# A change to a kernel

A Trainium2 kernel in raw Bass. Each change is traced through the code before it is run; then its result is given, and at the end why.

## The inputs

From the reference program:

~~~python
D_MODEL = 1024
BATCH = 1
SEQ = 1024
DEPTH = 1
DEC_BATCH = 8
DEC_SEQ = 4
PAST_LEN = 256
PAGE_SIZE = 128
N_META = 16
ATT_WIDTH = D_MODEL // 2
POOL_WIDTH = D_MODEL - ATT_WIDTH
N_ATT_HEADS = 4
HEAD_DIM = ATT_WIDTH // N_ATT_HEADS
QK_DIM = HEAD_DIM // 2
ROPE_DIM = QK_DIM // 4
ROPE_THETA = 500000.0
POOL_WINDOWS = (2, 4, 8, 16)
N_POOL_GROUPS = len(POOL_WINDOWS)
POOL_GROUP_DIM = POOL_WIDTH // N_POOL_GROUPS
POOL_STATE = max(POOL_WINDOWS) - 1
IN_WIDTH = 3 * ATT_WIDTH + POOL_WIDTH
N_KEYS = 128
N_EXPERTS = N_KEYS * N_KEYS
PEER_HEADS = 8
PEER_QDIM = 256
PEER_HALF = PEER_QDIM // 2
PEER_TOPK = 16
PEER_BLOCK = 128
Q_BLOCK = 128
EPS = 1e-6
NEG = -1e30
kernel_name = 'hymba_diffattn_pool_peer_step'
_drawn_inputs = setup_inputs
def setup_inputs(seed: int = 0) -> dict:
    key = jax.random.key(seed)
    ks = jax.random.split(key, 26)
    f32 = jnp.float32
    n_pages = PAST_LEN // PAGE_SIZE
    n_pool = (DEC_BATCH * n_pages * 5) // 4
    nrm = lambda k, s, sc: jax.random.normal(k, s, f32) * sc
    gain = lambda k, s: 1.0 + 0.05 * jax.random.normal(k, s, f32)
    perm = jax.random.permutation(ks[5], n_pool)[:DEC_BATCH * n_pages]
    return {
        'x_prompt': nrm(ks[0], (BATCH, SEQ, D_MODEL), 1.0),
        'x_sample': nrm(ks[1], (DEC_BATCH, DEC_SEQ, D_MODEL), 1.0),
        'cache_k': nrm(ks[2], (DEPTH, n_pool, PAGE_SIZE, N_ATT_HEADS, 2 * QK_DIM), 1.0),
        'cache_v': nrm(ks[3], (DEPTH, n_pool, PAGE_SIZE, N_ATT_HEADS, HEAD_DIM), 1.0),
        'state_pool': nrm(ks[4], (DEPTH, DEC_BATCH, POOL_STATE, POOL_WIDTH), 1.0),
        'page_table': perm.reshape(DEC_BATCH, n_pages).astype(jnp.int32),
        'meta_tokens': nrm(ks[6], (N_META, D_MODEL), 1.0),
        'norm1_g': gain(ks[7], (DEPTH, D_MODEL)),
        'w_in': nrm(ks[8], (DEPTH, D_MODEL, IN_WIDTH), D_MODEL ** -0.5),
        'q_norm_g': gain(ks[9], (DEPTH, QK_DIM)),
        'k_norm_g': gain(ks[10], (DEPTH, QK_DIM)),
        'lambda_q1': nrm(ks[11], (DEPTH, QK_DIM), 0.1),
        'lambda_k1': nrm(ks[12], (DEPTH, QK_DIM), 0.1),
        'lambda_q2': nrm(ks[13], (DEPTH, QK_DIM), 0.1),
        'lambda_k2': nrm(ks[14], (DEPTH, QK_DIM), 0.1),
        'subln_g': gain(ks[15], (DEPTH, HEAD_DIM)),
        'w_pool': nrm(ks[16], (DEPTH, N_POOL_GROUPS, POOL_GROUP_DIM, POOL_GROUP_DIM), POOL_GROUP_DIM ** -0.5),
        'b_pool': nrm(ks[17], (DEPTH, N_POOL_GROUPS, POOL_GROUP_DIM), 0.02),
        'pool_scale': gain(ks[18], (DEPTH, POOL_WIDTH)),
        'w_out': nrm(ks[19], (DEPTH, D_MODEL, D_MODEL), D_MODEL ** -0.5),
        'norm2_g': gain(ks[20], (DEPTH, D_MODEL)),
        'w_query': nrm(ks[21], (DEPTH, D_MODEL, PEER_HEADS * PEER_QDIM), D_MODEL ** -0.5),
        'sub_keys': nrm(ks[22], (DEPTH, PEER_HEADS, 2, N_KEYS, PEER_HALF), PEER_HALF ** -0.5),
        'w_u': nrm(ks[23], (DEPTH, N_EXPERTS, D_MODEL), D_MODEL ** -0.5),
        'w_v': nrm(ks[24], (DEPTH, N_EXPERTS, D_MODEL), 0.3),
    }
def setup_inputs(seed=0):
    import zlib
    import numpy as np
    out = dict(_drawn_inputs(seed))
    spreads = {}
    factors = {'b_pool': 3.407}
    for name, (base, spread) in spreads.items():
        noise = np.random.default_rng([zlib.crc32(name.encode()), seed]).standard_normal(out[name].shape)
        drawn = base * np.exp(spread * noise) if base else spread * noise
        out[name] = __import__('jax').numpy.asarray(drawn.astype(out[name].dtype))
    for name, factor in factors.items():
        out[name] = (out[name] * factor).astype(out[name].dtype)
    return out
~~~

## The kernel

This version passes the check below. Parts that the changes do not touch are left out, as marked.

~~~python
import math
from contextlib import ExitStack
import concourse.bass as bass
from concourse import mybir
import numpy as np
F32 = mybir.dt.float32
BF16 = mybir.dt.bfloat16
I32 = mybir.dt.int32
U32 = mybir.dt.uint32
ALU = mybir.AluOpType
ACT = mybir.ActivationFunctionType
AX = mybir.AxisListType
P = 128
D = 1024
DC = D // P
# ... lines 16 to 20 left out
INW = 3 * ATT + 512
META = 16
SEQ = 1024
SEQS = 8
NEW = 4
PAST = 256
# ... lines 27 to 29 left out
LAST = TILES - 1
TAIL = META + SEQ - LAST * P
ROWS8 = TAIL + SEQS * NEW
KEYS = LAST * P
KTW = KEYS + ROWS8
WINDOWS = (2, 4, 8, 16)
STATE = 15
PH = 8
NK = 128
TOPK = 16
GROUPS = 2 * PH
# ... lines 41 to 47 left out
SW = PAST + ROWS8
FOLD = 64
ROWSF = FOLD + ROWS8
TOPU = 10
# ... lines 52 to 56 left out
class Plan:
# ... lines 58 to 61 left out
    sample_out = sample0 + samplew * SEQS // GRP
# ... lines 63 to 65 left out
    x1 = project + 2 * DC
# ... lines 67 to 69 left out
    take = (route + DC, route + 2 * DC, route + 3 * DC, route + 4 * DC)
    top = take[0] + 1
    gate = top + 4 * TOPU
# ... lines 73 to 80 left out
    def __call__(self, sem, more=1):
# ... lines 82 to 84 left out
        for sem, n in self.count.items():
            self.eng.sem_inc(sem, -n)
        self.count = {}
def build(nc, x, xT, g1T, w_in, gqk, cs, mt, mst, state, w_pool, b_poolT, scaleT, wqT, skT, g2T, g2b, lams,
          rows01, w_out, subT, mask, mext, msam, ktc, vc, pages, wuv, iota,
          y_all, k_all, v_all, p_last, state_old):
    with ExitStack() as ctx:
# ... lines 92 to 95 left out
        def sem(name):
            return ctx.enter_context(nc.semaphore(name))
        sam_dram = nc.dram_tensor("sam_dram", [P, ATT], F32).ap()
        qp_dram = nc.dram_tensor("qp_dram", [TILES, P, 1024], F32).ap()
        big1 = sb("big1", 16384)
        big2 = sb("big2", 16384)
        KT = sb("KT", HEADS * KTW)
        V = sb("V", TILES * ATT)
        work = sb("work", 4096)
        h2c = sb("h2c", D)
        g2w = sb("g2w", D)
        maskw = sb("maskw", 512)
        qpw = sb("qpw", 1024)
        slot5 = sb("slot5", 2 * D)
        ext = sb("ext", 2 * ROWS8 + P)
        emask = sb("emask", ROWS8)
        ident = sb("ident", P)
        fold_id = sb("fold_id", ROWS8)
        diag = sb("diag", SLOTS * P)
        idx_n = sb("idx_n", PICKS, I32)
        idx_c = sb("idx_c", PICKS, I32)
        gate_n = sb("gate_n", PICKS)
        gate_c = sb("gate_c", PICKS)
        dots = sb("dots", SLOTS)
        gel = sb("gel", SLOTS)
        amp = sb("amp", SLOTS)
# ... lines 122 to 128 stand in the diff
        att = maskw
        w_route = big2[:, :].rearrange("p (c n) -> p c n", c=DC)
        KT3 = KT[:, :].rearrange("p (h n) -> p h n", h=HEADS)
        V3 = V[:, :].rearrange("p (t n) -> p t n", t=TILES)
        def part(lo, n):
            return big2[:, lo:lo + n]
        hxT = [part(0, 1024), part(1024, 1024)]
        hx = [part(2048, 1024), part(3072, 1024)]
        hqk = [part(4096, 1024), part(5120, 1024)]
        hsq = part(6144, 1024)
        hgqk = part(7168, 1024)
        hp = [part(8192, 512), part(8704, 512)]
        hdT = part(9216, 512)
        hqp = [part(9728, 1024), part(10752, 1024)]
        hmt = [part(11776, 1024), part(12800, 1024)]
        hcs = [part(13824, ROPE), part(13840, ROPE)]
        hwp = part(13856, 512)
        hst = part(14368, 512)
        hmst = part(14880, 512)
        hrope = part(15392, 512)
        hg1 = part(15904, DC)
        e0, e1, aT, x1n = (work[:, a:a + 1024] for a in (0, 1024, 2048, 3072))
        scores = work[:, 0:2048].rearrange("p (g n) -> p g n", g=GROUPS)
        cand = work[:, 0:2048].rearrange("p (h n) -> p h n", h=PH)
        onehot = work[:, 0:2048].rearrange("p (h k j) -> p h k j", h=PH, k=TOPK)
        skT_sb = work[:, 0:2048].rearrange("p (j n) -> p j n", j=GROUPS)
        qT = qpw[:, 0:512].rearrange("p (h n) -> p h n", h=HEADS)
        pyT = qpw[:, 512:1024].rearrange("p (g n) -> p g n", g=HEADS)
        sv = qpw[:, 0:256].rearrange("p (g k) -> p g k", g=GROUPS)
        si = qpw[:, 256:512].bitcast(U32).rearrange("p (g k) -> p g k", g=GROUPS)
        sif = qpw[:, 512:768].rearrange("p (g k) -> p g k", g=GROUPS)
# ... lines 160 to 164 left out
        sam = big1[:, 8192:16384]
# ... lines 166 to 169 left out
        msam_sb = [sam[:, 3008 + SW * g:3008 + SW * (g + 1)] for g in range(SEQS // GRP)]
# ... lines 171 to 189 left out
        Y = pb("Y", 1024)
        S0 = pb("S0", 1024)
        S1 = pb("S1", 1024)
        T = pb("T", 512)
        O = pb("O", 512)
        S = [S0, S1]
        zbank = [Y[:, 0:512], Y[:, 512:1024], S0[:, 0:512], S0[:, 512:1024]]
# ... lines 197 to 200 left out
        pe_own, act_own, dve_own, pool_own = sem("pe_own"), sem("act_own"), sem("dve_own"), sem("pool_own")
        c_w_in = [sem(f"c_w_in{c}") for c in range(DC)]
# ... lines 203 to 205 left out
        c_pe = sem("c_pe")
        c_sp = sem("c_sp")
        ident_pe, ident_act = sem("ident_pe"), sem("ident_act")
        eps_ready = sem("eps_ready")
        p0_ready = sem("p0_ready")
        x_in = [sem("x_in0"), sem("x_in1")]
        xT_in = [sem("xT_in0"), sem("xT_in1")]
        mt_in = [sem("mt_in0"), sem("mt_in1")]
        cs_in = [sem("cs_in0"), sem("cs_in1")]
        in_free = sem("in_free")
        xg_ready = sem("xg_ready")
        z_ready = sem("z_ready")
        z_free = sem("z_free")
        sq_ready = sem("sq_ready")
        r1_ready = sem("r1_ready")
        qk_raw = sem("qk_raw")
        ss16_ready, rs16_ready = sem("ss16_ready"), sem("rs16_ready")
        qk_ready = sem("qk_ready")
        k_store = sem("k_store")
        v_store = sem("v_store")
        qp_store = sem("qp_store")
        stored = sem("stored")
        qk_free = sem("qk_free")
        p_ready = sem("p_ready")
        qTp_ready, qTp_free = sem("qTp_ready"), sem("qTp_free")
# ... lines 231 to 238 stand in the diff
        folded = sem("folded")
        route_w = sem("route_w")
        wo_in, wo_ready = sem("wo_in"), sem("wo_ready")
        lam_ready, lam_done = sem("lam_ready"), sem("lam_done")
        a_over = sem("a_over")
        x1n_free = sem("x1n_free")
        mask_in = sem("mask_in")
        qp_in = sem("qp_in")
        x1_in = sem("x1_in")
        s_free = sem("s_free")
        s_ready = sem("s_ready")
        nm_ready, exp_ready = sem("nm_ready"), sem("exp_ready")
        a_ready, a_used = sem("a_ready"), sem("a_used")
        t_free, t_ready = sem("t_free"), sem("t_ready")
        t_evac = sem("t_evac")
        o_ready, o_free = sem("o_ready"), sem("o_free")
        att_raw = sem("att_raw")
        ss4_ready, rs4_ready = sem("ss4_ready"), sem("rs4_ready")
        att_ready = sem("att_ready")
        proj_ready = sem("proj_ready")
        x1_ready, x1_sq = sem("x1_ready"), sem("x1_sq")
# ... lines 260 to 282 left out
        def tile_rows(t):
            return P if not isinstance(t, int) or t < LAST else ROWS8
        @block.sync
        def _(sp):
            n = Counter(sp)
            def head_load(t, par):
                sp.wait_ge(in_free, n(in_free))
                sp.dma_start(hxT[par], xT[t]).then_inc(xT_in[par], 16)
                sp.dma_start(hx[par], x[t]).then_inc(x_in[par], 16)
                sp.dma_start(hcs[par], cs[t]).then_inc(cs_in[par], 16)
                sp.dma_start(hmt[par], mt[t]).then_inc(mt_in[par], 16)
            def head_store(t, par):
                r = tile_rows(t)
                sp.wait_ge(k_store, n(k_store))
                sp.dma_start(k_all[t][0:r, :], hqk[par][0:r, 512:1024]).then_inc(stored, 16)
                sp.wait_ge(v_store, n(v_store))
                sp.dma_start(v_all[t][0:r, :], V3[0:r, t, :]).then_inc(stored, 16)
                if r < P:
                    sp.dma_start(p_last, hp[par][0:r, :]).then_inc(stored, 16)
                sp.wait_ge(qp_store, n(qp_store, 2))
                sp.dma_start(qp_dram[t], hqp[par]).then_inc(stored, 16)
                sp.wait_ge(stored, n(stored, 64 if r < P else 48))
                sp.sem_inc(qk_free, 1)
# ... lines 306 to 313 stand in the diff
                    sp.dma_start(g2c, g2T).then_inc(c_dve, 16)
                    sp.dma_start(subc, subT).then_inc(c_dve, 16)
                    sp.dma_start(r01, rows01).then_inc(c_dve, 16)
                    sp.dma_start(emask[:, :], mext).then_inc(c_dve, 16)
# ... lines 318 to 328 stand in the diff
            n.settle()
            with sp.Fori(0, LAST // 2) as j:
                head_load(2 * j + 1, 1)
                head_store(2 * j, 0)
# ... lines 333 to 345 stand in the diff
                sp.dma_start(qpw[:, :], qp_dram[t]).then_inc(qp_in, 16)
            def x_load(t):
                sp.wait_ge(x1n_free, n(x1n_free))
                sp.dma_start(x1n, x[t]).then_inc(x1_in, 16)
            def sample_load():
                for g in range(SEQS // GRP):
                    sp.dma_start(msam_sb[g], msam[g]).then_inc(sam_in, 16)
                sp.dma_start(sam_q.rearrange("p h n -> p (h n)"), qp_dram[LAST][:, 0:512]).then_inc(sam_in, 16)
                for i in range(2 * SEQS):
                    g, what, b = i // (2 * GRP), (ktc, vc)[i // GRP % 2], i % GRP
                    sp.wait_ge(kv_free, n(kv_free))
                    for j in range(PAGES):
                        at = (GRP * g + b) * PAGES + j
                        page = sp.value_load(pt[0:1, at:at + 1], min_val=0, max_val=ktc.shape[0] - 1)
                        sp.dma_start(sam_kv[i % 2][:, j * 512:(j + 1) * 512], what[page]).then_inc(kv_in[i % 2], 16)
                sp.wait_ge(sam_store, n(sam_store))
                sp.dma_start(sam_dram, sam_o).then_inc(stored, 16)
                sp.wait_ge(stored, n(stored, 16))
                sp.sem_inc(sam_stored, 1)
            def y_out(t):
                r = tile_rows(t)
                sp.wait_ge(y_store, n(y_store))
                sp.dma_start(y_all[t][0:r, :], (aT if r == P else e0)[0:r, :]).then_inc(stored, 16)
                sp.wait_ge(stored, n(stored, 16))
# ... lines 370 to 375 stand in the diff
            with sp.Fori(0, LAST - 1) as t:
                x_load(t + 1)
                a_load(t + 2)
                y_out(t)
                n.settle()
            x_load(LAST)
            sp.wait_ge(add_free, n(add_free))
            sp.dma_start(add_o, sam_dram).then_inc(add_in, 16)
            y_out(LAST - 1)
            y_out(LAST)
        @block.gpsimd
        def _(pool):
            n = Counter(pool)
            pool.memset(ident[:, :], 0.0).then_inc(pool_own, 1)
            pool.memset(hp[1], 0.0).then_inc(p0_ready, 1)
            pool.wait_ge(pool_own, n(pool_own))
            pool.affine_select(out=ident[:, :], in_=ident[:, :], compare_op=ALU.not_equal, fill=1.0,
                               base=0, pattern=[[-1, P]], channel_multiplier=1).then_inc(pool_own, 1)
            pool.wait_ge(pool_own, n(pool_own))
            pool.memset(fold_id[:, :], 0.0).then_inc(pool_own, 1)
            pool.wait_ge(pool_own, n(pool_own))
# ... lines 397 to 400 left out
            pool.sem_inc(ident_pe, 1)
# ... lines 402 to 404 left out
            def head(par):
                pool.wait_ge(xT_in[par], n(xT_in[par], 16))
                v = hxT[par].rearrange("p (c n) -> p c n", c=DC)
                pool.tensor_tensor(v, v, hg1.unsqueeze(2).to_broadcast([P, DC, P]), ALU.mult).then_inc(pool_own, 1)
# ... lines 409 to 412 left out
                head(1)
                n.settle()
            head(0)
            pool.sem_inc(head_over, 1)
            n.settle()
            def gather(r, steps):
                for k in range(steps):
                    if k == 0:
                        pool.wait_ge(idx_lo, n(idx_lo))
                    if k == PICKS // 2:
                        pool.wait_ge(idx_hi, n(idx_hi))
                    pool.wait_ge(slot_free[SLOT[k]], n(slot_free[SLOT[k]]))
                    pool.indirect_dma_start(ring[SLOT[k]][0:r, :], None, wuv,
                                            bass.IndirectOffsetOnAxis(ap=idx_c[0:r, k:k + 1], axis=0)
                                            ).then_inc(landed[SLOT[k]], 16)
                n.settle()
            with pool.Fori(0, LAST):
                gather(P, PICKS)
            gather(ROWSF, PICKS // 2)
        @block.tensor
        def _(pe):
# ... lines 434 to 448 stand in the diff
                mm.then_inc(qTp_ready, 1)
                pe.wait_ge(kTp_free, n(kTp_free))
                for h in range(HEADS):
                    mm = pe.transpose(kTp[:, h * P:(h + 1) * P], hqk[par][:, 512 + h * P:512 + (h + 1) * P], ident[:, :])
# ... lines 453 to 458 stand in the diff
                    mm = pe.matmul(dTp[:, s], hp[1 - par][:, s], hmt[par][:, 512 + g * P:512 + (g + 1) * P],
                                   start=False, stop=not last)
                    if last:
                        r = SEQS * STATE
                        mm = pe.matmul(dTp[:, s], hst[0:r, s], hmst[0:r, s], start=False, stop=True)
                mm.then_inc(dTp_ready, 1)
                pe.wait_ge(dT_ready, n(dT_ready))
                pe.wait_ge(py_free, n(py_free))
                for g in range(4):
# ... lines 468 to 478 stand in the diff
            with pe.Fori(1, LAST // 2):
                head(0)
# ... lines 481 to 487 stand in the diff
                if j % 4 == 0:
                    pe.wait_ge(wq_in[j // 4], n(wq_in[j // 4], 16))
                pe.wait_ge(fold_free, n(fold_free))
                bank = S[j % 2]
                for c in range(DC):
                    mm = pe.matmul(bank[:, c * P:(c + 1) * P], wqT_sb[:, j, c * P:(c + 1) * P], skT_sb[:, j, :],
# ... lines 494 to 500 stand in the diff
                c, m = divmod(u, 2)
                r = slice(QK * c, QK * c + QK)
                if h == 0 and u == 0:
                    pe.wait_ge(qp_in, n(qp_in, 16))
                if u == 0:
                    pe.wait_ge(s_free, n(s_free))
                mm = pe.matmul(S[c][:, m * 512:(m + 1) * 512], qT[r, h, :], KT3[r, h, m * 512:(m + 1) * 512],
                               start=True, stop=True)
                if m == 1 and not last:
                    mm.then_inc(s_ready, 1)
                if u == 3 and last:
                    pe.wait_ge(t_free, n(t_free))
                    for c in range(2):
                        r = slice(QK * c, QK * c + QK)
                        pe.matmul(T[:, c * ROWS8:(c + 1) * ROWS8], qT[r, h, :], KT3[r, h, KEYS:KTW],
                                  start=True, stop=True).then_inc(pe_own, 1)
                        pe.wait_ge(pe_own, n(pe_own))
                    pe.sem_inc(s_ready, 2)
            def flip(m, last):
                if m == 2:
                    if last:
# ... lines 522 to 527 left out
                for i in range(4):
                    b = 4 * m + i
                    mm = pe.transpose(T[:, i * P:(i + 1) * P], e0[:, b * P:(b + 1) * P], ident[:, :])
                mm.then_inc(t_ready, 1)
            def values(h, u, last):
# ... lines 533 to 537 left out
                for b in (2 * u, 2 * u + 1):
                    mm = pe.matmul(O[:, h * P:(h + 1) * P], aT[:, b * P:(b + 1) * P], V3[:, b, h * P:(h + 1) * P],
                                   start=(b == 0), stop=(b == LAST - 1) and not last, skip_group_check=True)
                if u == 3 and last:
                    mm = pe.matmul(O[:, h * P:(h + 1) * P], exT[0:ROWS8, :], V3[0:ROWS8, LAST, h * P:(h + 1) * P],
                                   start=False, stop=True, skip_group_check=True)
                if u == 3 and h == HEADS - 1:
                    mm.then_inc(o_ready, 1)
            def sample_scores(b):
# ... lines 547 to 549 left out
                for h in range(HEADS):
# ... lines 551 to 553 left out
                    for i in range(PAGES):
                        pe.matmul(sam_s[:, i * P:(i + 1) * P], w, sam_kv[b % 2][:, (i * HEADS + h) * P:(i * HEADS + h + 1) * P],
                                  start=a and i == 0, stop=z, skip_group_check=True)
                    mm = pe.matmul(sam_s[:, PAST:SW], w, KT3[:, h, KEYS:KTW], start=False, stop=z,
                                   skip_group_check=True)
                mm.then_inc(qz_free, 1)
# ... lines 560 to 565 left out
            def sample_values(b):
                pe.wait_ge(qz_ready, n(qz_ready))
                pe.wait_ge(kv_in[b % 2], n(kv_in[b % 2], 32))
                for h in range(HEADS):
                    z = b == SEQS - 1
                    for i in range(PAGES + 1):
# ... lines 572 to 576 left out
                        mm = pe.matmul(sam_y[:, h * P:(h + 1) * P], w, v, start=(b == 0 and h == 0 and i == 0),
                                       stop=z and i == PAGES, skip_group_check=True)
                mm.then_inc(qz_free, 1)
            def flip_att():
                pe.wait_ge(att_ready, n(att_ready))
                pe.wait_ge(t_free, n(t_free))
                for h in range(HEADS):
                    mm = pe.transpose(T[:, h * P:(h + 1) * P], att[:, h * P:(h + 1) * P], ident[:, :])
                mm.then_inc(t_ready, 1)
            def project(u):
# ... lines 587 to 591 left out
                mm = pe.matmul(S0[:, m * 512:(m + 1) * 512], lhs, w_out_sb[:, c, m * 512:(m + 1) * 512],
                               start=(c == 0), stop=(c == DC - 1), skip_group_check=True)
                if u == 2 * DC - 1:
                    mm.then_inc(proj_ready, 1)
            def flip_x1(m):
# ... lines 597 to 599 left out
                for i in range(4):
                    b = 4 * m + i
                    mm = pe.transpose(T[:, i * P:(i + 1) * P], x1n[:, b * P:(b + 1) * P], ident[:, :])
                mm.then_inc(t_ready, 1)
            def route(u):
                q, c = divmod(u, DC)
# ... lines 606 to 608 left out
                mm = pe.matmul(route_bank[q], aT[:, c * P:(c + 1) * P], w_route[:, c, q * 512:(q + 1) * 512],
                               start=(c == 0), stop=(c == DC - 1), skip_group_check=True)
                if c == DC - 1:
                    mm.then_inc(route_ready, 1)
            def a_part(k, last=False, samples=False):
                at = Plan
# ... lines 615 to 621 left out
                if samples:
                    for g in range(SEQS // GRP):
# ... lines 624 to 633 left out
                if at.project <= k < at.project + 2 * DC:
# ... lines 635 to 638 left out
                if at.route <= k < at.route + 4 * DC:
                    route(k - at.route)
            def g_step(k, r, steps):
# ... lines 642 to 646 left out
                for m in range(2):
                    mm = pe.matmul(Y[0:w, m * 512:(m + 1) * 512], diag[0:r, s * P:s * P + w],
                                   ring[s][0:r, D + m * 512:D + (m + 1) * 512],
                                   start=(k == 0), stop=(k == steps - 1), skip_group_check=True)
                mm.then_inc(slot_free[s] if k < steps - 1 else y_ready, 1)
                if k == Plan.residual:
                    for m in range(2):
                        mm = pe.matmul(Y[0:w, m * 512:(m + 1) * 512], ident[:, 0:w], x1n[:, m * 512:(m + 1) * 512],
                                       start=False, stop=False, skip_group_check=True)
                    mm.then_inc(x1n_read, 1)
# ... lines 657 to 667 left out
            for k in range(PICKS // 2):
                g_step(k, ROWSF, PICKS // 2)
        @block.scalar
        def _(act):
            n = Counter(act)
            act.sem_inc(z_free, 4)
            act.sem_inc(qTp_free, 1)
            act.sem_inc(t_free, 1)
            act.sem_inc(o_free, 1)
            act.wait_ge(eps_ready, n(eps_ready))
            n.settle()
            def head(par, t):
                act.wait_ge(x_in[par], n(x_in[par], 16))
                act.activation(hx[par], hx[par], ACT.Square, accum_out=ss1).then_inc(act_own, 1)
                act.wait_ge(act_own, n(act_own))
                act.activation(rs1, ss1, ACT.Sqrt, scale=1.0 / D, bias=eps).then_inc(sq_ready, 1)
                act.wait_ge(r1_ready, n(r1_ready))
                act.wait_ge(qk_free, n(qk_free))
                for q in range(4):
                    act.wait_ge(z_ready, n(z_ready))
                    dst = [hqk[par][:, 0:512], hqk[par][:, 512:1024], V3[:, t, :], hp[par]][q]
# ... lines 689 to 694 stand in the diff
                        act.wait_ge(ss16_ready, n(ss16_ready))
                        act.activation(rs16, ss16, ACT.Sqrt, scale=1.0 / QK, bias=eps).then_inc(rs16_ready, 1)
                act.sem_inc(p_ready, 1)
                act.sem_inc(v_store, 1)
                act.wait_ge(qTp_ready, n(qTp_ready))
                act.activation(hqp[par][:, 0:512], qTp, ACT.Copy).then_inc(act_own, 1)
                act.wait_ge(act_own, n(act_own))
                act.sem_inc(qTp_free, 1)
                act.sem_inc(qp_store, 1)
                act.wait_ge(dTp_ready, n(dTp_ready))
                act.activation(hdT, dTp, ACT.Copy).then_inc(dT_ready, 1)
            with act.Fori(0, LAST // 2) as j:
                head(0, 2 * j)
                head(1, 2 * j + 1)
                n.settle()
            head(0, LAST)
            n.settle()
            act.wait_ge(lam_ready, n(lam_ready))
            act.activation(lamt[:, 2:4], lamt[:, 0:2], ACT.Exp).then_inc(lam_done, 1)
            act.sem_inc(head_over, 1)
            act.wait_ge(ident_act, n(ident_act))
# ... lines 716 to 732 left out
            def a_part(k, last=False, samples=False):
                at = Plan
# ... lines 735 to 744 left out
                if samples:
                    for g in range(SEQS // GRP):
# ... lines 747 to 808 left out
                act.activation(diag[0:r, s * P:s * P + w], (ident if r == P else fold_id)[0:r, 0:w], ACT.Copy,
                               scale=amp[0:r, s:s + 1]).then_inc(diag_ready, 1)
            for k in range(PICKS):
                a_part(k, samples=True)
            n.settle()
            with act.Fori(0, LAST - 1):
                for k in range(PICKS):
                    g_step(k, P)
                    a_part(k)
                n.settle()
            for k in range(PICKS):
                g_step(k, P)
                a_part(k, last=True)
            for k in range(PICKS // 2):
                g_step(k, ROWSF)
        @block.vector
        def _(dve):
            n = Counter(dve)
            dve.memset(eps, EPS).then_inc(dve_own, 1)
            dve.wait_ge(dve_own, n(dve_own))
            dve.sem_inc(eps_ready, 1)
            dve.sem_inc(in_free, 2)
# ... lines 831 to 842 stand in the diff
                                         in1=att[:, i * 128 + QK:(i + 1) * 128], scale=1.0, scalar=0.0,
# ... lines 844 to 849 stand in the diff
                dve.reciprocal(rs1, rs1).then_inc(r1_ready, 1)
                dve.wait_ge(qk_raw, n(qk_raw))
                qk = hqk[par]
                qk3 = qk.rearrange("p (g n) -> p g n", g=16)
                dve.tensor_tensor(hsq, qk, qk, ALU.mult).then_inc(dve_own, 1)
                dve.wait_ge(dve_own, n(dve_own))
                dve.tensor_reduce(ss16, hsq.rearrange("p (g n) -> p g n", g=16), AX.X, ALU.add).then_inc(ss16_ready, 1)
                dve.wait_ge(rs16_ready, n(rs16_ready))
                dve.reciprocal(rs16, rs16).then_inc(dve_own, 1)
                dve.wait_ge(dve_own, n(dve_own))
                dve.tensor_tensor(qk3, qk3, rs16.unsqueeze(2).to_broadcast([P, 16, QK]), ALU.mult)\
                    .then_inc(dve_own, 1)
                dve.wait_ge(dve_own, n(dve_own))
                dve.tensor_tensor(qk, qk, hgqk, ALU.mult).then_inc(dve_own, 1)
                dve.wait_ge(dve_own, n(dve_own))
                dve.wait_ge(cs_in[par], n(cs_in[par], 16))
                a, b = qk3[:, :, 0:HALF], qk3[:, :, HALF:ROPE]
                cos = hcs[par][:, 0:HALF].unsqueeze(1).to_broadcast([P, 16, HALF])
                sin = hcs[par][:, HALF:ROPE].unsqueeze(1).to_broadcast([P, 16, HALF])
                tmp = [hrope[:, i * 128:(i + 1) * 128].rearrange("p (g n) -> p g n", g=16) for i in range(4)]
                for to, u, w in zip(tmp, (a, b, b, a), (cos, sin, cos, sin)):
                    dve.tensor_tensor(to, u, w, ALU.mult).then_inc(dve_own, 1)
                dve.wait_ge(dve_own, n(dve_own, 4))
                dve.tensor_tensor(a, tmp[0], tmp[1], ALU.subtract).then_inc(dve_own, 1)
                dve.tensor_tensor(b, tmp[2], tmp[3], ALU.add).then_inc(dve_own, 1)
                dve.wait_ge(dve_own, n(dve_own, 2))
                dve.sem_inc(qk_ready, 1)
                dve.sem_inc(k_store, 1)
                dve.wait_ge(kTp_ready, n(kTp_ready))
                w = P if not isinstance(t, int) or t < LAST else ROWS8
                dve.tensor_copy(KT3[:, :, bass.ds(t * P, w)],
                                kTp.rearrange("p (h n) -> p h n", h=HEADS)[:, :, 0:w]).then_inc(dve_own, 1)
                dve.wait_ge(dve_own, n(dve_own))
                dve.sem_inc(kTp_free, 1)
                dve.wait_ge(py_ready, n(py_ready))
                for g in range(4):
                    dve.tensor_scalar(hqp[par][:, 512 + g * P:512 + (g + 1) * P], pyp[:, g * P:(g + 1) * P],
# ... lines 887 to 893 stand in the diff
                head(1, 2 * j + 1)
# ... lines 895 to 900 stand in the diff
                                  S[j % 2][:, :].rearrange("p (c n) -> p c n", c=DC),
# ... lines 902 to 907 stand in the diff
            dve.wait_ge(dve_own, n(dve_own))
            dve.tensor_scalar(coef[:, 1:2], lamt[:, 0:1], -LAM_INIT, None, ALU.add).then_inc(dve_own, 1)
            dve.wait_ge(dve_own, n(dve_own))
            dve.memset(coef[:, 0:1], 1.0).then_inc(dve_own, 1)
            dve.tensor_copy(coef[:, 2:3], r01[:, 0:1]).then_inc(dve_own, 1)
            dve.tensor_tensor(coef[:, 3:4], coef[:, 1:2], r01[:, 0:1], ALU.mult).then_inc(dve_own, 1)
            dve.scalar_tensor_tensor(scoef, r01[:, 2:3], coef[:, 1:2], r01[:, 1:2], ALU.mult, ALU.add)\
                .then_inc(dve_own, 1)
            dve.wait_ge(dve_own, n(dve_own, 4))
            dve.wait_ge(wo_in, n(wo_in, 16))
            for c in range(HEADS):
                dve.tensor_scalar(w_out_sb[:, c, :], w_out_sb[:, c, :], subc, 1.0 - LAM_INIT, ALU.mult, ALU.mult)\
                    .then_inc(dve_own, 1)
            dve.wait_ge(dve_own, n(dve_own, HEADS))
            dve.sem_inc(wo_ready, 1)
            n.settle()
            def scale_mask(h, c, last):
                if c == 0:
                    if h == 0:
                        dve.wait_ge(mask_in, n(mask_in, 16))
                    else:
# ... lines 929 to 966 left out
            def sample(k, g, s):
                for i in range(GRP):
                    b = GRP * g + i
                    if k == s + 2 * i:
                        if b == 0:
                            dve.wait_ge(sam_in, n(sam_in, 16 * (SEQS // GRP + 1)))
# ... lines 973 to 1091 left out
            def a_part(k, last=False, samples=False):
                at = Plan
# ... lines 1094 to 1100 left out
                if samples:
                    for g in range(SEQS // GRP):
# ... lines 1103 to 1136 left out
                if at.top <= k < at.top + 4 * TOPU:
                    top_part(*divmod(k - at.top, TOPU))
# ... lines 1139 to 1144 left out
                if k == at.gate + 2:
# ... lines 1146 to 1153 left out
                    dve.sem_inc(a_over, 1)
            def promote_lo(last=False):
                half = slice(0, PICKS // 2)
                dve.tensor_copy(idx_c[:, half], idx_n[:, half]).then_inc(dve_own, 1)
                dve.wait_ge(dve_own, n(dve_own))
                if last:
                    dve.tensor_copy(idx_c[FOLD:ROWSF, half], idx_n[0:ROWS8, PICKS // 2:]).then_inc(dve_own, 1)
                    dve.wait_ge(dve_own, n(dve_own))
                dve.sem_inc(idx_lo, 1)
# ... lines 1163 to 1184 left out
                    dve.sem_inc(dot_ready, 1)
            def finish(r, last_slot):
                dve.wait_ge(y_ready, n(y_ready))
                dve.sem_inc(slot_free[last_slot], 1)
                dve.tensor_copy((aT if r == P else e0)[0:r, :], Y[0:r, :]).then_inc(dve_own, 1)
                dve.wait_ge(dve_own, n(dve_own))
                dve.sem_inc(y_free, 1)
                dve.sem_inc(y_store, 1)
            def g_rest(t, last):
                for k in range(EARLY, PICKS):
                    g_step(t, k, P)
                    if k == Plan.x1n_free:
                        dve.wait_ge(x1n_read, n(x1n_read))
                        dve.sem_inc(x1n_free, 1)
                    a_part(k, last)
                    if k == Plan.promote:
                        promote_lo(last)
            def turn(t, last):
                promote(last)
                for k in range(EARLY):
                    g_step(t, k, ROWSF if last else P)
# ... lines 1206 to 1212 stand in the diff
            n.settle()
            with dve.Fori(0, LAST - 1) as t:
                g_rest(t, False)
                turn(t + 1, False)
                n.settle()
            g_rest(LAST - 1, True)
            turn(LAST, True)
            for k in range(EARLY, PICKS // 2):
                g_step(LAST, k, ROWSF)
            finish(ROWS8, SLOT[PICKS // 2 - 1])
def rotary_table():
    pos = np.zeros(TILES * P)
    pos[:META + SEQ] = np.arange(META + SEQ)
    pos[META + SEQ:LAST * P + ROWS8] = PAST + np.arange(SEQS * NEW) % NEW
    inv = (np.float32(500000.0) ** (-np.arange(0, ROPE, 2, dtype=np.float32) / ROPE)).astype(np.float32)
    ang = (pos.astype(np.float32)[:, None] * inv[None, :]).astype(np.float64)
    return np.concatenate([np.cos(ang), np.sin(ang)], 1).astype(np.float32).reshape(TILES, P, ROPE)
def pool_tables():
    cur = np.zeros((TILES, P, 2, 4, P), np.float32)
    old = np.zeros((SEQS, STATE, 4, P), np.float32)
    for g, w in enumerate(WINDOWS):
# ... lines 1234 to 1239 left out
        for b in range(SEQS):
            for s in range(NEW):
                p = TAIL + NEW * b + s
                for q in range(s - w + 1, s + 1):
                    if q >= 0:
                        cur[LAST, TAIL + NEW * b + q, 0, g, p] += 1.0 / w
                    else:
                        old[b, STATE + q, g, p] += 1.0 / w
                cur[LAST, p, 0, g, p] -= 1
    return cur.reshape(TILES, P, 1024), old.reshape(SEQS * STATE, 512)
def masks(bf16):
# ... lines 1251 to 1257 left out
    sample = np.full((SEQS // GRP, P, SW), NEG, np.float32)
    sample[:, :, :PAST] = 0
    for g in range(SEQS // GRP):
# ... lines 1261 to 1265 left out
def kernel(x_prompt, x_sample, cache_k, cache_v, state_pool, page_table, meta_tokens, norm1_g, w_in,
           q_norm_g, k_norm_g, lambda_q1, lambda_k1, lambda_q2, lambda_k2, subln_g, w_pool, b_pool,
           pool_scale, w_out, norm2_g, w_query, sub_keys, w_u, w_v):
# ... lines 1269 to 1271 left out
    a = {k: np.asarray(v) for k, v in dict(
        x_prompt=x_prompt, x_sample=x_sample, cache_k=cache_k, cache_v=cache_v, state_pool=state_pool,
        page_table=page_table, meta_tokens=meta_tokens, norm1_g=norm1_g, w_in=w_in, q_norm_g=q_norm_g,
        k_norm_g=k_norm_g, lambda_q1=lambda_q1, lambda_k1=lambda_k1, lambda_q2=lambda_q2,
        lambda_k2=lambda_k2, subln_g=subln_g, w_pool=w_pool, b_pool=b_pool, pool_scale=pool_scale,
        w_out=w_out, norm2_g=norm2_g, w_query=w_query, sub_keys=sub_keys, w_u=w_u, w_v=w_v).items()}
# ... lines 1278 to 1284 left out
    mt, mst = pool_tables()
# ... lines 1286 to 1291 left out
    ins = dict(
        x=x,
        xT=x.reshape(TILES, P, DC, P).transpose(0, 3, 2, 1).reshape(TILES, P, D),
        g1T=a["norm1_g"].reshape(DC, P).T,
        w_in=a["w_in"][0].reshape(DC, P, INW),
        gqk=np.concatenate([wide(np.tile(a["q_norm_g"], 8)), wide(np.tile(a["k_norm_g"], 8))], 1),
        cs=rotary_table(), mt=mt, mst=mst,
        state=a["state_pool"][0].reshape(SEQS * STATE, 512),
        w_pool=a["w_pool"][0].transpose(1, 0, 2).reshape(P, 512),
        b_poolT=a["b_pool"][0].T, scaleT=a["pool_scale"].reshape(4, P).T,
        wqT=a["w_query"][0].T.reshape(GROUPS, P, D),
        skT=a["sub_keys"][0].reshape(GROUPS, NK, P).transpose(2, 0, 1),
        g2T=a["norm2_g"].reshape(DC, P).T, g2b=wide(a["norm2_g"]),
        lams=np.concatenate([wide(a[k]) for k in ("lambda_q1", "lambda_k1", "lambda_q2", "lambda_k2")], 1),
        rows01=rows01, w_out=a["w_out"][0], subT=a["subln_g"].reshape(P, 1),
# ... lines 1307 to 1309 left out
        pages=a["page_table"].reshape(1, -1),
# ... lines 1311 to 1313 left out
    outs = dict(y_all=(TILES, P, D), k_all=(TILES, P, 512), v_all=(TILES, P, 512), p_last=(ROWS8, 512),
                state_old=(SEQS, STATE - NEW, 512))
# ... lines 1316 to 1327 left out
    return (y[META:n_p].reshape(1, SEQ, D), y[n_p:n_all].reshape(SEQS, NEW, D),
            k[:n_p].reshape(1, 1, n_p, HEADS, P), v[:n_p].reshape(1, 1, n_p, HEADS, P),
            p_new[TAIL - STATE:TAIL].reshape(1, 1, STATE, 512),
            k[n_p:n_all].reshape(1, SEQS, NEW, HEADS, P), v[n_p:n_all].reshape(1, SEQS, NEW, HEADS, P),
            np.concatenate([res["out_state_old"], p_new[TAIL:].reshape(SEQS, NEW, 512)], 1)[None])
~~~

## The check

Each version is built for the chip and then run in the instruction-level simulator with its race detector on. The run must end, and the outputs must be finite and agree with the reference within bounds. A version can fail by a data race, a semaphore race, a deadlock, NaN or inf, wrong values, a read of memory that it has not written, or a refusal by the build. The simulator fills memory that was never written with NaN and refuses most reads of bytes that still belong to an earlier tile.

## Change 1, to the kernel above

~~~diff
--- before.py
+++ after.py
@@ -122,7 +122,7 @@
         iota16 = sb("iota16", TOPK)
         sm = sb("sm", P)
         pt = sb("pt", SEQS * PAGES, I32)
-        w_in_sb = big1[:, :].rearrange("p (c n) -> p c n", c=DC)
+        w_in_sb = big1[:, :].rearrange("p (q c n) -> p q c n", q=4, c=DC)
         wqT_sb = big1[:, :].rearrange("p (j n) -> p j n", j=GROUPS)
         w_out_sb = big1[:, 0:8192].rearrange("p (c n) -> p c n", c=DC)
         ring = [big1[:, 8192 + 2048 * i:8192 + 2048 * (i + 1)] for i in range(4)] + [slot5[:, :]]
@@ -231,8 +231,7 @@
         kTp_ready, kTp_free = sem("kTp_ready"), sem("kTp_free")
         dTp_ready, dT_ready = sem("dTp_ready"), sem("dT_ready")
         py_ready, py_free = sem("py_ready"), sem("py_free")
-        pe_done = sem("pe_done")
-        head_pe = sem("head_pe")
+        w_in_free = sem("w_in_free")
         head_over = sem("head_over")
         wq_in = [sem(f"wq_in{i}") for i in range(4)]
         fold_ready, fold_free = sem("fold_ready"), sem("fold_free")
@@ -306,8 +305,8 @@
             sp.dma_start(hg1, g1T).then_inc(c_pool, 16)
             head_load(0, 0)
             for c in range(DC):
-                sp.dma_start(w_in_sb[:, c, :], w_in[c]).then_inc(c_w_in[c], 16)
-                if c == 1:
+                sp.dma_start(w_in_sb[:, :, c, :], w_in[c].rearrange("p (q n) -> p q n", q=4)).then_inc(c_w_in[c], 16)
+                if c == 3:
                     sp.dma_start(hgqk, gqk).then_inc(c_dve, 16)
                     sp.dma_start(bpT, b_poolT).then_inc(c_dve, 16)
                     sp.dma_start(scT, scaleT).then_inc(c_dve, 16)
@@ -318,11 +317,11 @@
                     sp.dma_start(att[:, 0:256], lams).then_inc(c_dve, 16)
                     sp.dma_start(g2w[:, :], g2b).then_inc(c_dve, 16)
                     sp.dma_start(iota16[:, :], iota).then_inc(c_dve, 16)
-                    sp.dma_start(hwp, w_pool).then_inc(c_pe, 16)
-                    sp.dma_start(hst[0:SEQS * STATE, :], state).then_inc(c_pe, 16)
-                    sp.dma_start(hmst[0:SEQS * STATE, :], mst).then_inc(c_pe, 16)
-                    sp.dma_start(skT_sb, skT).then_inc(c_pe, 16)
-                    sp.dma_start(pt[0:1, :], pages).then_inc(c_sp, 16)
+            sp.dma_start(hwp, w_pool).then_inc(c_pe, 16)
+            sp.dma_start(hst[0:SEQS * STATE, :], state).then_inc(c_pe, 16)
+            sp.dma_start(hmst[0:SEQS * STATE, :], mst).then_inc(c_pe, 16)
+            sp.dma_start(skT_sb, skT).then_inc(c_pe, 16)
+            sp.dma_start(pt[0:1, :], pages).then_inc(c_sp, 16)
             sp.dma_start(state_old, state.rearrange("(b j) n -> b j n", b=SEQS)[:, NEW:STATE, :]).then_inc(stored, 16)
             sp.wait_ge(stored, n(stored, 16))
             sp.wait_ge(c_sp, n(c_sp, 16))
@@ -333,13 +332,12 @@
                 head_load(2 * j + 2, 0)
                 head_store(2 * j + 1, 1)
                 n.settle()
+            for q in range(4):
+                sp.wait_ge(w_in_free, n(w_in_free))
+                sp.dma_start(wqT_sb[:, 4 * q:4 * q + 4, :], wqT[4 * q:4 * q + 4].rearrange("j p n -> p j n"))\
+                    .then_inc(wq_in[q], 16)
             head_store(LAST, 0)
             sp.sem_inc(head_over, 1)
-            sp.wait_ge(head_pe, n(head_pe))
-            for j in range(0, GROUPS, 4):
-                sp.dma_start(wqT_sb[:, j:j + 4, :], wqT[j:j + 4].rearrange("j p n -> p j n")).then_inc(wq_in[j // 4], 16)
-            sp.wait_ge(folded, n(folded))
-            sp.dma_start(w_out_sb, w_out.rearrange("(c p) n -> p c n", p=P)).then_inc(wo_in, 16)
             def a_load(t):
                 sp.wait_ge(a_over, n(a_over))
                 sp.dma_start(mask_sb, mask[t]).then_inc(mask_in, 16)
@@ -370,6 +368,9 @@
                 sp.sem_inc(y_stored, 1)
             a_load(0)
             x_load(0)
+            sp.wait_ge(folded, n(folded))
+            sp.dma_start(w_out_sb, w_out.rearrange("(c p) n -> p c n", p=P)).then_inc(wo_in, 16)
+            sp.wait_ge(folded, n(folded))
             sample_load()
             a_load(1)
             n.settle()
@@ -434,15 +435,25 @@
             n = Counter(pe)
             def head(par, first=False, last=False):
                 pe.wait_ge(xg_ready, n(xg_ready))
-                for q in range(4):
-                    pe.wait_ge(z_free, n(z_free))
+                if first:
+                    pe.wait_ge(z_free, n(z_free, 4))
                     for c in range(DC):
-                        if first and q == 0:
-                            pe.wait_ge(c_w_in[c], n(c_w_in[c], 16))
-                        mm = pe.matmul(zbank[q], hxT[par][:, c * P:(c + 1) * P],
-                                       w_in_sb[:, c, q * 512:(q + 1) * 512], start=(c == 0), stop=(c == DC - 1))
-                    mm.then_inc(z_ready, 1)
+                        pe.wait_ge(c_w_in[c], n(c_w_in[c], 16))
+                        for q in range(4):
+                            mm = pe.matmul(zbank[q], hxT[par][:, c * P:(c + 1) * P], w_in_sb[:, q, c, :],
+                                           start=(c == 0), stop=(c == DC - 1), skip_group_check=True)
+                            if c == DC - 1:
+                                mm.then_inc(z_ready, 1)
+                else:
+                    for q in range(4):
+                        pe.wait_ge(z_free, n(z_free))
+                        for c in range(DC):
+                            mm = pe.matmul(zbank[q], hxT[par][:, c * P:(c + 1) * P], w_in_sb[:, q, c, :],
+                                           start=(c == 0), stop=(c == DC - 1))
+                        mm.then_inc(z_ready, 1)
                 pe.wait_ge(qk_ready, n(qk_ready))
+                if first:
+                    pe.wait_ge(ident_pe, n(ident_pe))
                 pe.wait_ge(qTp_free, n(qTp_free))
                 for h in range(HEADS):
                     mm = pe.transpose(qTp[:, h * P:(h + 1) * P], hqk[par][:, h * P:(h + 1) * P], ident[:, :])
@@ -453,6 +464,9 @@
                 mm.then_inc(kTp_ready, 1)
                 pe.wait_ge(p_ready, n(p_ready))
                 pe.wait_ge(mt_in[par], n(mt_in[par], 16))
+                if first:
+                    pe.wait_ge(p0_ready, n(p0_ready))
+                    pe.wait_ge(c_pe, n(c_pe, 64))
                 for g in range(4):
                     s = slice(g * P, (g + 1) * P)
                     pe.matmul(dTp[:, s], hp[par][:, s], hmt[par][:, s], start=True, stop=False)
@@ -468,11 +482,6 @@
                     s = slice(g * P, (g + 1) * P)
                     mm = pe.matmul(pyp[:, s], hwp[:, s], hdT[:, s], start=True, stop=True)
                 mm.then_inc(py_ready, 1)
-                pe.wait_ge(pe_done, n(pe_done))
-                pe.sem_inc(in_free, 1)
-            pe.wait_ge(ident_pe, n(ident_pe))
-            pe.wait_ge(p0_ready, n(p0_ready))
-            pe.wait_ge(c_pe, n(c_pe, 64))
             head(0, first=True)
             head(1)
             n.settle()
@@ -481,7 +490,6 @@
                 head(1)
                 n.settle()
             head(0, last=True)
-            pe.sem_inc(head_pe, 1)
             pe.sem_inc(head_over, 1)
             n.settle()
             for j in range(GROUPS):
@@ -494,7 +502,6 @@
                                    start=True, stop=True)
                 mm.then_inc(fold_ready, 1)
             pe.wait_ge(route_w, n(route_w))
-            pe.sem_inc(folded, 1)
             pe.wait_ge(wo_ready, n(wo_ready))
             n.settle()
             def scores_of(h, u, last):
@@ -689,6 +696,8 @@
                     act.activation(dst, zbank[q], ACT.Copy, scale=rs1).then_inc(act_own, 1)
                     act.wait_ge(act_own, n(act_own))
                     act.sem_inc(z_free, 1)
+                    if isinstance(t, int):
+                        act.sem_inc(w_in_free, 1)
                     if q == 1:
                         act.sem_inc(qk_raw, 1)
                     if q == 2:
@@ -831,12 +840,10 @@
             dve.sem_inc(qk_free, 2)
             dve.sem_inc(kTp_free, 1)
             dve.sem_inc(py_free, 1)
-            dve.sem_inc(fold_free, 2)
             dve.sem_inc(s_free, 1)
             dve.sem_inc(kv_free, 2)
             dve.sem_inc(y_stored, 2)
             dve.sem_inc(x1n_free, 1)
-            dve.sem_inc(a_over, 1)
             dve.wait_ge(c_dve, n(c_dve, 10 * 16))
             for i in range(2):
                 dve.tensor_tensor_reduce(out=att[:, i * 128:i * 128 + QK], in0=att[:, i * 128:i * 128 + QK],
@@ -844,6 +851,7 @@
                                          op0=ALU.mult, op1=ALU.add, accum_out=lamt[:, i:i + 1]).then_inc(dve_own, 1)
                 dve.wait_ge(dve_own, n(dve_own))
             dve.sem_inc(lam_ready, 1)
+            dve.sem_inc(a_over, 1)
             n.settle()
             def head(par, t):
                 dve.wait_ge(sq_ready, n(sq_ready))
@@ -887,7 +895,7 @@
                                       bpT[:, g:g + 1], scT[:, g:g + 1], ALU.add, ALU.mult).then_inc(dve_own, 1)
                 dve.wait_ge(dve_own, n(dve_own, 4))
                 dve.sem_inc(py_free, 1)
-                dve.sem_inc(pe_done, 1)
+                dve.sem_inc(in_free, 1)
                 dve.sem_inc(qp_store, 1)
             with dve.Fori(0, LAST // 2) as j:
                 head(0, 2 * j)
@@ -895,6 +903,7 @@
                 n.settle()
             head(0, LAST)
             dve.wait_ge(head_over, n(head_over, 4))
+            dve.sem_inc(fold_free, 2)
             for j in range(GROUPS):
                 dve.wait_ge(fold_ready, n(fold_ready))
                 dve.tensor_tensor(w_route[:, :, j * P:(j + 1) * P],
@@ -902,6 +911,8 @@
                                   g2c.unsqueeze(2).to_broadcast([P, DC, P]), ALU.mult).then_inc(dve_own, 1)
                 dve.wait_ge(dve_own, n(dve_own))
                 dve.sem_inc(fold_free, 1)
+                if j % (GROUPS // 2) == GROUPS // 2 - 1:
+                    dve.sem_inc(folded, 1)
             dve.sem_inc(route_w, 1)
             dve.wait_ge(lam_done, n(lam_done))
             dve.tensor_tensor(lamt[:, 0:1], lamt[:, 3:4], lamt[:, 2:3], ALU.subtract).then_inc(dve_own, 1)
@@ -1206,7 +1217,8 @@
                 finish(P, SLOT[PICKS - 1])
             for k in range(PICKS):
                 a_part(k, samples=True)
-            promote_lo()
+                if k == Plan.top + 2 * TOPU:
+                    promote_lo()
             promote()
             for k in range(EARLY):
                 g_step(0, k, P)
~~~

### Trace

1. Hunks in order.
- `w_in_sb` is re-viewed as [p, q, c, n]: quarter q is big1 columns 4096q..4096q+4095.
- `pe_done` and `head_pe` are removed, `w_in_free` is added.
- SP: the w_in loads scatter into four quarters; the `c_dve` loads move to c == 3, the `c_pe`/`c_sp` loads go after the loop.
- SP: the wqT loads move ahead of `head_store(LAST, 0)`, each behind `w_in_free`.
- SP: the w_out load moves after `x_load(0)`; there are now two waits on `folded`.
- PE head: the first tile runs c outer, q inner over `zbank`; the `ident_pe`, `p0_ready`, `c_pe` waits move inside; the `pe_done` wait and the `in_free` increment go.
- PE: the `head_pe` and `folded` increments go.
- ACT: `w_in_free` +1 per q when t is an int.
- DVE: `fold_free` +2 moves after `head_over`; `a_over` moves after `lam_ready`; DVE increments `in_free` and `folded`.
- DVE: `promote_lo()` moves into the first loop at `k == Plan.top + 2 * TOPU`.

2. Layout. 16384 = 4 x 8 x 512, so `w_in_sb[:, q, c, :]` holds columns 512q.. of chunk c, the same data as before. The DMA has 2 KiB runs and dim 0 stays the partition. `wqT_sb[:, 4q:4q+4, :]` is columns 4096q..4096q+4095, exactly quarter q. `w_out_sb` is 0..8191, groups j = 0..7.

3. First PE head. `z_free` starts at 4; PE waits for 4, then ACT adds 4 in its head, so head(1) waits for 5..8 as before. The four `zbank` entries are Y low, Y high, S0 low, S0 high, 512 fp32 each. The Trainium skill, page PSUM, says a first matmul clears bits only in its own bank, so the four interleaved groups do not disturb each other. `z_ready` fires for q = 0 at c = 7 while PE still writes banks 1..3; ACT reads bank 0 only, and matmuls complete in order. `ident` is first read by the transposes, after the moved wait; `hp[1]` and `hwp` are read after the `p0_ready` and `c_pe` waits. Each c still waits on `c_w_in[c]`.

4. wqT over w_in. In the ACT `Fori`, t is not an int; `head(0, LAST)` gives four increments for four SP waits. Increment q follows `wait_ge(z_ready)` and the copy of `zbank[q]`, and `z_ready` is attached to the last matmul reading quarter q in the last head. The overwrite of quarter q is therefore behind its last reader. Can SP block ACT? ACT's `qk_free` wait in tile 8 needs the store of tile 6, issued inside the SP loop, so it is met before SP reaches `w_in_free`.

5. `in_free` from DVE. It follows `py_ready`, which follows PE's reads of `hxT` and `hmt`; `hx` was read by ACT before `sq_ready`, `hcs` by DVE itself. The old PE increment came one hop after the same DVE point. Counts: 2 + 9 increments, 9 waits.

6. Fold. PE's j = 0 waits on `fold_free`, now given only after `head_over` reaches 4, so the writes to S0/S1 and `w_route` follow every engine's head. DVE increments `folded` at j = 7 and j = 15. The first follows `fold_ready` for j = 7, so PE has read wqT groups 0..7 before w_out lands there. The second precedes `sample_load`, which writes `sam` = big1[8192:], groups 8..15. PE waits on `wo_ready`, DVE on `wo_in`; SP reaches that DMA after `a_over`, `x1n_free` (both given at DVE's start) and `folded` 1, so no cycle forms.

7. Loads no longer behind `folded`. The removed block held `wait_ge(head_pe)` and `wait_ge(folded)`; `a_load(0)` and `x_load(0)` now follow only `head_store(LAST, 0)`. `x1n` is work[3072:4096], clear of `skT_sb` = work[0:2048], which the fold still reads. `qpw` is its own buffer and `qp_dram[0]` was stored under `stored` waits. `mask_sb` is defined in lines left out. If it shares `maskw` with `att`, the moved `dve.sem_inc(a_over, 1)` places the load after both reads of `att[:, 0:256]`, each closed by a `dve_own` wait. Whether it lies in big1 or work cannot be told from the printed lines.

8. Semaphores reset by `settle`. `settle` subtracts the waited count, with no clear. `w_in_free`, `folded`: one incrementing engine each, single steps. `c_pe` is waited at 64 for all four DMAs, `c_dve` at 160 for ten: hgqk, bpT, scT, g2c, subc, r01, emask, att, g2w, iota16, which matches. `in_free`: can SP's subtraction meet a later increment unordered? SP waits at most 2 per trip and DVE's credit runs 2 ahead, the same arithmetic with another producer; each wait value has one satisfying increment in DVE's program order.

9. `promote_lo` moved. It copies `idx_n[:, 0:PICKS // 2]` into `idx_c`, then `idx_lo` releases the gathers. Before, it ran after all PICKS steps. Now it runs after `a_part(Plan.top + 20)`. `top_part(*divmod(k - at.top, TOPU))` runs for offsets 0..39: four parts of ten steps. Offsets 0..9 are part 0, 10..19 part 1, and offset 20 is step 0 of part 2. So parts 0 and 1 are complete at that point, and `gate = top + 4 * TOPU` starts later, with further work at `gate + 2`. Is the low half of `idx_n` written by then? With PH = 8 and TOPK = 16, four parts match the four `take` quarters of two heads, and two parts cover heads 0..3, half of 128 picks. Whether the indices are written inside `top_part` or only at the gate steps is decided in lines left out, as is the value of `Plan.promote`. The separate `idx_lo`/`idx_hi` semaphores show the low half is released apart from the high half.

10. Early gathers. Pool's first gathers write `ring[SLOT[k]]`, four of which are big1[8192:16384], the same bytes as `sam` (`msam_sb`, `sam_kv`, `sam_q`, `sam_o`). They wait on `idx_lo` and `slot_free`. Are the sample accesses over by `top + 20`? `project` precedes `x1 = project + 2 * DC`, route, `take` and `top`; `sample_out` is a Plan point listed before `x1`. The last access is SP's `dma_start(sam_dram, sam_o)`, confirmed by `sam_stored`. The line that waits on `sam_stored`, and the first increments of `slot_free`, are left out. `idx_lo` still gets one increment in this phase, provided `top + 20 < PICKS`; `gate + 2` lies above it and is reached within the loop.

11. Weighing. Steps 2 to 6 and 8 close on printed lines: the riskiest printed access, wqT over quarter q of w_in, is closed by `act.sem_inc(w_in_free, 1)` behind `z_ready`, and w_out by `folded` at j = 7. No printed line shows a certain fault. Open points rest on unseen lines: the early gather against `sam` (a data race), the early read of `idx_n` (unwritten memory), and the place of `mask_sb`. The forecast is a pass, with a data race the likeliest alternative.

Verdict before the run: it passes the check (chance of passing: 66 in 100).

### Result

The version passed the check.

## Why change 1 passed

A near version failed with a data race:

~~~text
PsumBankConflict: PSUM bank conflict (core 0): PE WRITE(S1) and the earlier DVE READ(S1) both use PSUM bank 5, partitions 0-31, and nothing orders them: the earlier instruction is DVE instruction #154 and engine PE is only synchronized with DVE instructions through #153.
Prior Instruction I-6566 : DVE TensorCopy wait:S[kTp_ready]>=1 out=[dt.float32@KT_set+1024:[[4288, 128], [1072, 4], [1, 48]]] in=[dt.float32@S1_set+512:[[1024, 128], [128, 4], [1, 48]]]  update:S[dve_own]++1
[cut]
~~~

From that version to this one:

~~~diff
--- before.py
+++ after.py
@@ -841,5 +841,4 @@
             dve.sem_inc(kTp_free, 1)
             dve.sem_inc(py_free, 1)
-            dve.sem_inc(fold_free, 2)
             dve.sem_inc(s_free, 1)
             dve.sem_inc(kv_free, 2)
@@ -905,4 +904,5 @@
             head(0, LAST)
             dve.wait_ge(head_over, n(head_over, 4))
+            dve.sem_inc(fold_free, 2)
             for j in range(GROUPS):
                 dve.wait_ge(fold_ready, n(fold_ready))
~~~

The weakest place was the start of the fold, where PE writes `bank = S[j % 2]` after `pe.wait_ge(fold_free, n(fold_free))`. The message shows that `kTp` lies in S1 at column 512, bank 5, and that DVE's last head reads it: the TensorCopy behind `kTp_ready` copies 48 columns, which is `ROWS8` = 16 + 32.

In the original kernel PE ended every head with `pe.wait_ge(pe_done, n(pe_done))`, so it entered the fold only after DVE had finished that head. The change removes this wait. In the near version `dve.sem_inc(fold_free, 2)` still stood at DVE's start, so the fold matmuls for j = 0 and j = 1 had their credit at once; the message as cut does not print the PE instruction, but j = 1 is the only fold write to S1 on that early credit, since j = 3 needs increments that DVE gives after its last head. PE was synchronized with DVE through #153 only, and the copy is #154.

The passing version gives the two credits after `dve.wait_ge(head_over, n(head_over, 4))`, which follows `head(0, LAST)` on DVE, where the copy is closed by `dve.wait_ge(dve_own, n(dve_own))`. The deciding rule comes from the Trainium skill, page PSUM: two engines must not use one bank and quadrant at the same time without a semaphore between them, and a collision returns wrong data and an error status. The message states the same condition.

The trace in hindsight. Step 6 decided it, by placing the fold's S0/S1 writes after `head_over` reaches 4; it did not name `kTp` as the tenant of S1. Step 1 listed the removed `pe_done` wait, but step 5 followed it only for `in_free`. Step 11 ranked wqT over w_in as the riskiest printed access, while the near version failed at the fold's write to S1. No quoted number is false: 16384 = 4 x 8 x 512, ten `c_dve` loads, 2 + 9 `in_free` increments recount correctly. Steps 7, 9 and 10 rested on left-out lines, and step 9's two heads per part was a guess. The pass settles, for the simulator, the place of `mask_sb`, the early read of `idx_n` and the early gathers against `sam`; the chip was not run.

To carry over. When a change removes an end-of-phase wait between PE and another engine, list every PSUM bank that the next phase's first matmuls write, and check that each credit those matmuls wait for is given behind the last read of those banks, or that another wait of PE covers that read.
